# A change to a kernel

A Trainium2 kernel in Tile for eight cores. Each change is traced through the code before it is run; then its result is given, and at the end why.

## The inputs

From the reference program:

~~~python
D_MODEL = 2048
BATCH = 1
SEQ = 512
DEPTH = 1
D_MIX = D_MODEL
D_SGU = D_MIX // 2
D_NA = D_MIX - D_SGU
SGU_CHUNK = 128
SGU_GROUP = 128
SGU_GROUPS = D_SGU // SGU_GROUP
NA_HEAD_DIM = 64
NA_HEADS = D_NA // NA_HEAD_DIM
GRID_W = 64
NA_KH_MAX = 8
NA_KW = 16
NA_QC = 16
NA_KC = NA_QC + NA_KW
IN_SPLITS = (D_SGU, 2 * D_SGU, 3 * D_SGU, 3 * D_SGU + D_NA, 3 * D_SGU + 2 * D_NA, 3 * D_SGU + 3 * D_NA)
D_IN = 3 * D_SGU + 4 * D_NA
DEEPNORM_ALPHA = (2 * DEPTH) ** 0.25
DEEPNORM_BETA = (8 * DEPTH) ** -0.25
ADA_SCALE = 0.1
LN_EPS = 1e-5
kernel_name = "hybrid_sgu_natten_deepnorm_adaln"
_first_inputs = setup_float32
_narrow_inputs = setup_float32
_drawn_inputs = setup_float32
def setup_float32(seed: int = 0) -> dict:
    key = jax.random.key(0)
    ks = jax.random.split(key, 14)
    f32 = jnp.float32
    n = lambda k, s: jax.random.normal(k, s, f32)
    return {
        "x": n(ks[0], (BATCH, SEQ, D_MODEL)),
        "c": n(ks[1], (BATCH, D_MODEL)),
        "w_ada": n(ks[2], (DEPTH, D_MODEL, 3 * D_MODEL)) * (D_MODEL ** -0.5) * ADA_SCALE,
        "b_ada": n(ks[3], (DEPTH, 3 * D_MODEL)) * 0.01,
        "w_in": n(ks[4], (DEPTH, D_MODEL, D_IN)) * (D_MODEL ** -0.5),
        "sgu_norm_g": 1.0 + 0.02 * n(ks[5], (DEPTH, D_SGU)),
        "sgu_norm_b": 0.02 * n(ks[6], (DEPTH, D_SGU)),
        "w_spatial": n(ks[7], (DEPTH, SGU_GROUPS, SGU_CHUNK, SGU_CHUNK)) * (SGU_CHUNK ** -0.5),
        "b_spatial": 1.0 + 0.02 * n(ks[8], (DEPTH, SGU_GROUPS, SGU_CHUNK)),
        "rpb": 0.1 * n(ks[9], (DEPTH, NA_HEADS, 2 * NA_KH_MAX - 1, 2 * NA_KW - 1)),
        "w_out": n(ks[10], (DEPTH, D_MIX, D_MODEL)) * (D_MIX ** -0.5) * DEEPNORM_BETA,
        "ln_g": 1.0 + 0.02 * n(ks[11], (DEPTH, D_MODEL)),
        "ln_b": 0.02 * n(ks[12], (DEPTH, D_MODEL)),
    }
def setup_float32(seed=0):
    import zlib
    import numpy as np
    out = dict(_first_inputs(seed))
    spreads = {}
    factors = {'b_ada': 8.0,
     'sgu_norm_g': 8.0,
     'sgu_norm_b': 8.0,
     'b_spatial': 8.0,
     'rpb': 8.0,
     'ln_g': 2.905,
     'ln_b': 2.906}
    for name, (base, spread) in spreads.items():
        noise = np.random.default_rng([zlib.crc32(name.encode()), seed]).standard_normal(out[name].shape)
        drawn = base * np.exp(spread * noise) if base else spread * noise
        out[name] = __import__('jax').numpy.asarray(drawn.astype(out[name].dtype))
    for name, factor in factors.items():
        out[name] = (out[name] * factor).astype(out[name].dtype)
    return out
def setup_float32(seed=0):
    out = dict(_narrow_inputs(seed))
    wider = {'sgu_norm_g': 5.23,
     'sgu_norm_b': 5.03,
     'b_spatial': 5.85,
     'rpb': 4.42,
     'ln_g': 3.27,
     'ln_b': 3.27}
    for name, times in wider.items():
        mean = out[name].mean()
        out[name] = (mean + times * (out[name] - mean)).astype(out[name].dtype)
    return out
def setup_float32(seed=0):
    import zlib
    import numpy as np
    out = dict(_drawn_inputs(seed))
    spreads = {}
    factors = {}
    for name, (base, spread) in spreads.items():
        noise = np.random.default_rng([zlib.crc32(name.encode()), seed]).standard_normal(out[name].shape)
        drawn = base * np.exp(spread * noise) if base else spread * noise
        out[name] = __import__('jax').numpy.asarray(drawn.astype(out[name].dtype))
    for name, factor in factors.items():
        out[name] = (out[name] * factor).astype(out[name].dtype)
    return out
def setup_inputs():
    return {k: jnp.asarray(v).astype(jnp.bfloat16) for k, v in setup_float32(0).items()}
~~~

## The kernel

This version passes the check below. Lines that stand in the diff are not repeated here, as marked.

~~~python
import ml_dtypes
# ... lines 2 to 7 stand in the diff
ALU = mybir.AluOpType
AX = mybir.AxisListType
ALL = [list(range(8))]
NT = 512
KT = 16
ALPHA = 2.0 ** 0.25
EPS = 1e-5
BAND = (0, 64, 192, 256)
def input_shard_spec():
    eight = ("core_a", "core_b", "hbm")
    return {
        "x": (None, eight, None),
        "sgu_norm_g": (None, eight),
        "sgu_norm_b": (None, eight),
        "w_spatial": (None, eight, None, None),
        "b_spatial": (None, eight, None),
        "rpb": (None, eight, None, None),
        "w_out": (None, None, eight),
        "ln_g": (None, eight),
        "ln_b": (None, eight),
    }
def _window_mask():
    m = np.zeros((128, 3, 32), np.float32)
    for p in range(128):
        qc = (p // 64) * 8 + 7 - p % 8
        for t, (q0, band) in enumerate(((0, 0), (16, 8), (48, 32))):
            start = min(max(q0 + qc - 8, 0), 48)
            for kc in range(32):
                col = band + kc
                if not (start <= col < start + 16):
                    m[p, t, kc] = 1e30
    return m.reshape(128, 96).astype(ml_dtypes.bfloat16)
def _pair_mean():
    m = np.zeros((128, 128), np.float32)
    for p in range(128):
        m[p, p % 64] = m[p, 64 + p % 64] = 0.5
    return m
def kernel(tc, ins, outs):
    nc = tc.nc
    out = outs[0]
    x = ins["x"][0]
    w_ada = ins["w_ada"][0]
    w_in = ins["w_in"][0]
    w_out = ins["w_out"][0]
    b_ada = ins["b_ada"]
    ident_d = nc.inline_tensor(np.eye(128, dtype=np.float32).astype(ml_dtypes.bfloat16), name="ident_c")
    mask_d = nc.inline_tensor(_window_mask(), name="mask_c")
    pair_d = nc.inline_tensor(_pair_mean(), name="pair_c")
    rpb_pad = nc.dram_tensor("rpb_pad", [1024], BF)
    rpb_exp = nc.dram_tensor("rpb_exp", [2, 16, 15, 48], BF)
    with (
        tc.sbuf_pool(name="sb", bufs=1) as sb,
        tc.psum_pool(name="ps", bufs=1) as ps,
    ):
# ... lines 62 to 128 stand in the diff
    mv = sb.tile([128, 2], F32, name="xmv")
    nc.vector.bn_aggr(out=mv[:], in_=st[:].rearrange("p a b -> p (a b)"))
# ... lines 131 to 136 stand in the diff
    nc.vector.scalar_tensor_tensor(out=nv[:], in0=xm[:, 0:1], scalar=xm[:, 0:1], in1=xm[:, 1:2], op0=ALU.mult, op1=ALU.subtract)
    ve = sb.tile([128, 1], F32, name="ve")
# ... lines 139 to 150 stand in the diff
                nc.tensor.matmul(pa[:, jj:jj + 1], lhsT=ada_sb[q][:, t, 128 * jj:128 * jj + 128], rhs=sc[:, 16 + t:17 + t], start=t == 0, stop=t == 7, skip_group_check=True)
# ... lines 152 to 157 stand in the diff
        sh = sb.tile([128, 2, 2], F32, name=f"sh_{q}")
        nc.vector.tensor_tensor(out=sh[:], in0=mv4[:, :, 0, 0, :], in1=mv4[:, :, 0, 1, :], op=ALU.add)
        hq = sb.tile([128, 4, 64], BF, name=f"hq{q}")
        for i in range(4):
            kt = 4 * q + i
            src = xT[:, kt % 8, kt // 8, :]
            a, b = s1[:, i // 2, i % 2:i % 2 + 1], sh[:, i // 2, i % 2:i % 2 + 1]
            if i % 2:
                nc.scalar.activation(hq[:, i, :], src, ACT.Identity, scale=a, bias=b)
            else:
                nc.vector.tensor_scalar(out=hq[:, i, :], in0=src, scalar1=a, scalar2=b, op0=ALU.mult, op1=ALU.add)
# ... lines 169 to 218 stand in the diff
    def blocked(ap):
        return ap.rearrange("p (c r x) -> p c r x", r=8, c=8)
    qT = sb.tile([128, NT], BF, name="qT")
    kTt = sb.tile([128, NT], BF, name="kTt")
    vbT = sb.tile([128, NT], BF, name="vbT")
# ... lines 224 to 284 stand in the diff
        nc.vector.bn_stats(out=vst[:, n, :], in_=gv[:, n, :])
        nc.vector.bn_aggr(out=vmv[:, n, :], in_=vst[:, n, :])
# ... lines 287 to 299 stand in the diff
    b2 = sb.tile([128, 128], F32, name="b2")
# ... lines 301 to 373 stand in the diff
~~~

## The check

Each version is built for the chip and then run in the instruction-level simulator with its race detector on. The run must end, and the outputs must be finite and agree with the reference within bounds. A version can fail by a data race, a semaphore race, a deadlock, NaN or inf, wrong values, a read of memory that it has not written, or a refusal by the build. The simulator fills memory that was never written with NaN and refuses most reads of bytes that still belong to an earlier tile. Tile gives a tile its slot at its first write; tiles of one tag take their slots in the order in which the code first writes them, while other ready work may be reordered; a deadlock over slots is found when the kernel is built.

## Change 1, to the kernel above

~~~diff
--- before.py
+++ after.py
@@ -2,6 +2,8 @@
 import numpy as np
 import concourse.bass as bass
 from concourse import mybir
+from concourse.libnrt import PhysicalAddress
+from concourse.replica_groups import get_dma_mask_from_physical, logical_to_physical_core_id
 F32 = mybir.dt.float32
 BF = mybir.dt.bfloat16
 ACT = mybir.ActivationFunctionType
@@ -62,67 +64,105 @@
         mod = [sb.tile([128, 8, 2], F32, name=f"mod{q}") for q in range(4)]
         hall = [sb.tile([128, 8, 256], BF, name=f"hall{q}") for q in range(4)]
         xr_all = sb.tile([64, 8, 256], BF, name="xr_all")
-        ya_all = sb.tile([128, 8, NT], BF, name="ya_all")
-        yb_all = [sb.tile([128, 8, 128], BF, name=f"yb_all{t}") for t in range(4)]
+        yb_all = sb.tile([128, 8, NT], BF, name="yb_all")
+        ya_all = [sb.tile([128, 8, 128], BF, name=f"ya_all{t}") for t in range(4)]
         zall = [sb.tile([128, 8, 6], F32, name=f"zall{t}") for t in range(4)]
         oall = [sb.tile([128, 8, 256], BF, name=f"oall{t}") for t in range(4)]
-        landing = [*mod, *hall, xr_all, ya_all, *yb_all, *zall, *oall]
+        landing = [*mod, *hall, xr_all, *ya_all, yb_all, *zall, *oall]
         with tc.collective(replica_groups=ALL, shared_outs=[t[:] for t in landing], sems=len(landing)) as cc:
             slot = {id(t): cc.sems[i] for i, t in enumerate(landing)}
+            def deliver(parts):
+                for arm in tc.SwitchCoreId([mybir.EngineType.Pool], n=512):
+                    rank = arm.logical % 8
+                    first = arm.logical - rank
+                    pa = PhysicalAddress.from_phys(logical_to_physical_core_id(first, arm.node_id_4, trn_type="TRN2"), node_id=arm.node_id_4)
+                    mask = get_dma_mask_from_physical(arm.pa.phys, pa.phys)
+                    for dst, src in parts:
+                        cc.remote_dma(dst[:, rank, :], src, remote_sem=slot[id(dst)], pid=pa.pnc, routing_id=pa.rid, dma_engine_mask=mask)
+                    if rank == 0:
+                        for dst, src in parts:
+                            total = sum(
+                                get_dma_mask_from_physical(logical_to_physical_core_id(first + r, arm.node_id_4, trn_type="TRN2"), pa.phys).bit_count()
+                                for r in range(8)
+                            )
+                            cc.wait_inc(slot[id(dst)], total, acquire=[dst[:]])
             def gather(dst, src, **how):
                 how = how or {"repeat": "R p f -> S p R f"}
                 n = cc.remote_dma_broadcast_einops(dst[:], src, remote_sem=slot[id(dst)], **how)
                 cc.wait_inc(slot[id(dst)], n, acquire=[dst[:]])
                 return cc.last_trigger
-            _body(tc, nc, sb, ps, gather, ins, out, x, w_ada, w_in, w_out, b_ada, ident_d, mask_d, pair_d,
+            _body(tc, nc, sb, ps, gather, deliver, ins, out, x, w_ada, w_in, w_out, b_ada, ident_d, mask_d, pair_d,
                   rpb_pad, rpb_exp, mod, hall, xr_all, ya_all, yb_all, zall, oall)
-def _body(tc, nc, sb, ps, gather, ins, out, x, w_ada, w_in, w_out, b_ada, ident_d, mask_d, pair_d,
+def _body(tc, nc, sb, ps, gather, deliver, ins, out, x, w_ada, w_in, w_out, b_ada, ident_d, mask_d, pair_d,
           rpb_pad, rpb_exp, mod, hall, xr_all, ya_all, yb_all, zall, oall):
+    E = mybir.EngineType
+    with tc.manual_schedule(engines={E.PE, E.Activation, E.DVE, E.Pool, E.SP}):
+        pid, o = _front(tc, nc, sb, ps, gather, ins, out, x, w_ada, w_in, w_out, b_ada, ident_d, mask_d, pair_d,
+                        rpb_pad, rpb_exp, mod, hall, xr_all, ya_all, yb_all, zall)
+    deliver([(oall[t], o[t][:]) for t in range(4)])
+    with tc.If(pid == 0):
+        for t in range(4):
+            nc.sync.dma_start(out=out[0, 128 * t:128 * t + 128, :], in_=oall[t][:].rearrange("p a f -> p (a f)"))
+def _front(tc, nc, sb, ps, gather, ins, out, x, w_ada, w_in, w_out, b_ada, ident_d, mask_d, pair_d,
+           rpb_pad, rpb_exp, mod, hall, xr_all, ya_all, yb_all, zall):
+    paced = []
+    def load(dst, src, ns):
+        ins = nc.sync.dma_start(out=dst, in_=src)
+        ahead = 0
+        for j in range(len(paced) - 1, -1, -1):
+            if ahead >= 2600:
+                tc.add_manual_dep(ins.ins, paced[j][0].ins.name, mybir.DependencyInfo(mybir.DependencyClass.Sync, mybir.DependencyReason.DATA), reason="pace")
+                break
+            ahead += paced[j][1]
+        paced.append((ins, ns))
+    def row(ap):
+        return ap.rearrange("(o f) -> o f", o=1)
     xs = sb.tile([128, 1024], BF, name="xs")
     nc.scalar.dma_start(out=xs[0:64, :], in_=x[:, 0:1024])
     nc.sync.dma_start(out=xs[64:128, :], in_=x[:, 1024:2048])
     pid = nc.sync.partition_id()
     pair, half = pid // 2, pid % 2
     comp, kp = pair % 2, pair // 2
-    c_sb = sb.tile([128, 24], BF, name="c_sb")
-    c_v = ins["c"][0].rearrange("(p t) -> p t", p=128)
-    nc.sync.dma_start(out=c_sb[:, 16:24], in_=c_v[:, bass.ds(half * 8, 8)])
-    nc.scalar.dma_start(out=c_sb[:, 0:16], in_=c_v)
-    pairm = sb.tile([128, 128], F32, name="pairm")
-    nc.scalar.dma_start(out=pairm[:], in_=pair_d[:, :])
-    ident = sb.tile([128, 128], BF, name="ident")
-    nc.scalar.dma_start(out=ident[:], in_=ident_d[:, :])
     ada_v = w_ada.rearrange("(p t) c -> p t c", p=128)
     ada_sb = [sb.tile([128, 8, 256], BF, name=f"ada{q}") for q in range(4)]
     acol = comp * 2048 + kp * 256
     bada = sb.tile([128, 4, 2], BF, name="bada")
     def load_ada(q):
-        return nc.sync.dma_start(out=ada_sb[q][:], in_=ada_v[:, bass.ds(half * 8, 8), bass.ds(acol + q * 512, 256)])
+        load(ada_sb[q][:], ada_v[:, bass.ds(half * 8, 8), bass.ds(acol + q * 512, 256)], 1560)
     w_v = w_in.rearrange("(t p) c -> p t c", p=128)
     SEG = {"u": 0, "v": 1, "za": 2, "q": 3, "k": 4, "vb": 5, "zb": 6}
     w_sb = {s: sb.tile([128, KT, 128], BF, name=f"w_{s}") for s in SEG}
     def load_w(s, lo, hi):
-        nc.sync.dma_start(out=w_sb[s][:, lo:hi, :], in_=w_v[:, lo:hi, bass.ds(pid * 128 + SEG[s] * 1024, 128)])
+        load(w_sb[s][:, lo:hi, :], w_v[:, lo:hi, bass.ds(pid * 128 + SEG[s] * 1024, 128)], 182 * (hi - lo))
     load_ada(0)
+    pairm = sb.tile([128, 128], F32, name="pairm")
+    nc.scalar.dma_start(out=pairm[:], in_=pair_d[:, :])
+    ident = sb.tile([128, 128], BF, name="ident")
+    nc.scalar.dma_start(out=ident[:], in_=ident_d[:, :])
+    c_sb = sb.tile([128, 24], BF, name="c_sb")
+    c_v = ins["c"][0].rearrange("(p t) -> p t", p=128)
+    nc.scalar.dma_start(out=c_sb[:, 0:16], in_=c_v)
+    nc.sync.dma_start(out=c_sb[:, 16:24], in_=c_v[:, bass.ds(half * 8, 8)])
+    load_ada(1)
     for q in range(4):
         nc.sync.dma_start(out=bada[:, q, :], in_=b_ada[0, bass.ds(acol + q * 512, 256)].rearrange("(j p) -> p j", j=2))
-    load_ada(1)
     FIRST = ("q", "k", "vb", "v")
     for q in range(4):
         for s in FIRST:
             load_w(s, 4 * q, 4 * q + 4)
         if q < 2:
             load_ada(q + 2)
+    zeros = sb.tile([1, 64], BF, name="zeros")
+    nc.gpsimd.memset(zeros[:], 0.0)
+    nc.gpsimd.dma_start(out=row(rpb_pad[32:962]), in_=row(ins["rpb"][0].rearrange("h a b -> (h a b)")))
+    nc.gpsimd.dma_start(out=row(rpb_pad[0:32]), in_=zeros[:, 0:32])
+    nc.gpsimd.dma_start(out=row(rpb_pad[962:1024]), in_=zeros[:, 0:62])
     mhalf = sb.tile([128, 4], F32, name="mhalf")
     nc.vector.memset(mhalf[:], -0.5)
     ones = sb.tile([128, 128], BF, name="ones")
     nc.vector.memset(ones[:], 1.0)
-    tc_ = sb.tile([128, 24], F32, name="tanh_c")
-    nc.scalar.activation(tc_[:], c_sb[:], ACT.Tanh, scale=0.5)
-    sc_f = sb.tile([128, 24], F32, name="sc_f")
-    nc.vector.scalar_tensor_tensor(out=sc_f[:], in0=tc_[:], scalar=1.0, in1=c_sb[:], op0=ALU.add, op1=ALU.mult)
-    sc = sb.tile([128, 24], BF, name="sc")
-    nc.vector.tensor_scalar(out=sc[:], in0=sc_f[:], scalar1=0.5, scalar2=None, op0=ALU.mult)
+    eps_t = sb.tile([128, 1], F32, name="eps_t")
+    nc.vector.memset(eps_t[:], EPS / (ALPHA * ALPHA))
     st = sb.tile([128, 2, 6], F32, name="xst")
     for j in range(2):
         nc.vector.bn_stats(out=st[:, j, :], in_=xs[:, 512 * j:512 * j + 512])
@@ -131,6 +171,12 @@
     nc.vector.scalar_tensor_tensor(out=mv[:, 1:2], in0=mv[:, 0:1], scalar=mv[:, 0:1], in1=mv[:, 1:2], op0=ALU.mult, op1=ALU.add)
     pm = ps.tile([128, 2], F32, name="pm", tag="s", bufs=2)
     nc.tensor.matmul(pm[:], lhsT=pairm[:], rhs=mv[:], start=True, stop=True)
+    tc_ = sb.tile([128, 24], F32, name="tanh_c")
+    nc.scalar.activation(tc_[:], c_sb[:], ACT.Tanh, scale=0.5)
+    sc_f = sb.tile([128, 24], F32, name="sc_f")
+    nc.vector.scalar_tensor_tensor(out=sc_f[:], in0=tc_[:], scalar=1.0, in1=c_sb[:], op0=ALU.add, op1=ALU.mult)
+    sc = sb.tile([128, 24], BF, name="sc")
+    nc.vector.tensor_scalar(out=sc[:], in0=sc_f[:], scalar1=0.5, scalar2=None, op0=ALU.mult)
     xm = sb.tile([128, 2], F32, name="xm")
     nc.vector.tensor_copy(xm[:], pm[:])
     nv = sb.tile([128, 1], F32, name="nv")
@@ -139,12 +185,7 @@
     nc.vector.tensor_scalar(out=ve[:], in0=nv[:], scalar1=-1.0, scalar2=EPS, op0=ALU.mult, op1=ALU.add)
     xrs = sb.tile([128, 1], F32, name="xrs")
     nc.gpsimd.tensor_tensor(out=xrs[:], in0=ve[:], in1=mhalf[:, 0:1], op=ALU.pow)
-    xh = sb.tile([128, 1024], BF, name="xh")
-    nc.vector.tensor_scalar(out=xh[:], in0=xs[:], scalar1=xm[:, 0:1], scalar2=xrs[:], op0=ALU.subtract, op1=ALU.mult)
-    xT = ps.tile([128, 8, 2, 64], BF, name="xT", tag="t", bufs=2)
-    for j in range(8):
-        nc.tensor.transpose(xT[:, j, :, :].rearrange("p a b -> p (a b)"), xh[:, 128 * j:128 * j + 128], ident[:])
-    for q in range(4):
+    def modulation(q):
         pa = ps.tile([128, 2], F32, name="pa", tag="s", bufs=2)
         for jj in range(2):
             for t in range(8):
@@ -152,6 +193,13 @@
         mine = sb.tile([128, 2], F32, name=f"mod_mine{q}")
         nc.vector.scalar_tensor_tensor(out=mine[:], in0=bada[:, q, :], scalar=0.5, in1=pa[:], op0=ALU.mult, op1=ALU.add)
         gather(mod[q], mine[:])
+    modulation(0)
+    xh = sb.tile([128, 1024], BF, name="xh")
+    nc.vector.tensor_scalar(out=xh[:], in0=xs[:], scalar1=xm[:, 0:1], scalar2=xrs[:], op0=ALU.subtract, op1=ALU.mult)
+    xT = ps.tile([128, 8, 2, 64], BF, name="xT", tag="t", bufs=2)
+    for j in range(8):
+        nc.tensor.transpose(xT[:, j, :, :].rearrange("p a b -> p (a b)"), xh[:, 128 * j:128 * j + 128], ident[:])
+    def modulate(q):
         mv4 = mod[q][:].rearrange("p (k c h) j -> p k c h j", k=2, c=2)
         s1 = sb.tile([128, 2, 2], F32, name=f"s1_{q}")
         nc.vector.scalar_tensor_tensor(out=s1[:], in0=mv4[:, :, 1, 0, :], scalar=1.0, in1=mv4[:, :, 1, 1, :], op0=ALU.add, op1=ALU.add)
@@ -169,50 +217,71 @@
         gather(hall[q], hq[:].rearrange("p k t -> p (k t)"))
     def hT(kt):
         return hall[kt // 4][:, :, 64 * (kt % 4):64 * (kt % 4) + 64]
-    zeros = sb.tile([1, 64], BF, name="zeros")
-    nc.gpsimd.memset(zeros[:], 0.0)
-    nc.gpsimd.dma_start(out=rpb_pad[0:32].rearrange("(o f) -> o f", o=1), in_=zeros[:, 0:32])
-    nc.gpsimd.dma_start(out=rpb_pad[962:1024].rearrange("(o f) -> o f", o=1), in_=zeros[:, 0:62])
-    nc.gpsimd.dma_start(out=rpb_pad[32:962].rearrange("(o f) -> o f", o=1), in_=ins["rpb"][0].rearrange("h a b -> (h a b)").rearrange("(o f) -> o f", o=1))
+    acc = {s: ps.tile([128, NT], F32, name=f"p{s}", tag="acc", bufs=4) for s in FIRST}
+    def first(q, segs):
+        for s in segs:
+            for kt in range(4 * q, 4 * q + 4):
+                nc.tensor.matmul(acc[s][:], lhsT=w_sb[s][:, kt, :], rhs=hT(kt), start=kt == 0, stop=kt == KT - 1)
+    mask = sb.tile([128, 3, 32], BF, name="mask")
+    nc.scalar.dma_start(out=mask[:], in_=mask_d[:, :].rearrange("p (t c) -> p t c", t=3))
+    wsp = sb.tile([128, 128], BF, name="wsp")
+    nc.scalar.dma_start(out=wsp[:], in_=ins["w_spatial"][0, 0])
+    modulate(0)
+    modulation(1)
     wide = [sb.tile([128, 8, 48], BF, name=f"wide{h}") for h in range(2)]
     for h in range(2):
         nc.gpsimd.dma_start(out=rpb_exp[h], in_=bass.AP(tensor=rpb_pad, offset=32 + h * 465 - 16, ap=[[1, 16], [31, 15], [1, 48]]))
+    modulate(1)
+    first(0, ("q", "k"))
+    modulation(2)
+    first(0, ("vb", "v"))
+    modulate(2)
+    for h in range(2):
         for b in range(2):
             src = bass.AP(tensor=rpb_exp, offset=(h * 16 + 8 * (1 - b)) * 720, ap=[[48, 8], [720, 8], [1, 384]])
             nc.gpsimd.dma_start(out=wide[h][64 * b:64 * b + 64], in_=src)
-    mask = sb.tile([128, 3, 32], BF, name="mask")
-    nc.gpsimd.dma_start(out=mask[:], in_=mask_d[:, :].rearrange("p (t c) -> p t c", t=3))
-    wsp = sb.tile([128, 128], BF, name="wsp")
-    nc.gpsimd.dma_start(out=wsp[:], in_=ins["w_spatial"][0, 0])
+    first(1, ("q",))
+    modulation(3)
+    first(1, ("k", "vb", "v"))
+    modulate(3)
     bsp = sb.tile([1, 128], BF, name="bsp")
     nc.gpsimd.dma_start(out=bsp[:], in_=ins["b_spatial"][0])
     sg = sb.tile([128, 1], BF, name="sg")
     nc.gpsimd.dma_start(out=sg[:], in_=ins["sgu_norm_g"][0].rearrange("(p o) -> p o", o=1))
     sbb = sb.tile([128, 128], BF, name="sbb")
     nc.gpsimd.dma_start(out=sbb[:], in_=ins["sgu_norm_b"][0:1, :].broadcast_to([128, 128]))
+    lng = sb.tile([128, 256], BF, name="lng")
+    nc.gpsimd.dma_start(out=lng[:], in_=ins["ln_g"][0:1, :].broadcast_to([128, 256]))
+    lnb = sb.tile([128, 256], BF, name="lnb")
+    nc.gpsimd.dma_start(out=lnb[:], in_=ins["ln_b"][0:1, :].broadcast_to([128, 256]))
     load_w("u", 0, 8)
     load_w("u", 8, 16)
+    load_w("zb", 0, 8)
+    load_w("zb", 8, 16)
+    gate_sb = sb.tile([128, KT, 256], BF, name="gate")
+    bgate = sb.tile([128, 2], BF, name="bgate")
+    nc.sync.dma_start(out=bgate[:], in_=b_ada[0, bass.ds(pid * 256 + 4096, 256)].rearrange("(j p) -> p j", j=2))
+    for i in range(2):
+        load(gate_sb[:, 8 * i:8 * i + 8, :], ada_v[:, 8 * i:8 * i + 8, bass.ds(pid * 256 + 4096, 256)], 1560)
     load_w("za", 0, 8)
     load_w("za", 8, 16)
-    gate_sb = sb.tile([128, KT, 256], BF, name="gate")
-    nc.sync.dma_start(out=gate_sb[:], in_=ada_v[:, :, bass.ds(pid * 256 + 4096, 256)])
-    bgate = sb.tile([128, 2], BF, name="bgate")
-    nc.sync.dma_start(out=bgate[:], in_=b_ada[0, bass.ds(pid * 256 + 4096, 256)].rearrange("(j p) -> p j", j=2))
-    load_w("zb", 0, 8)
-    load_w("zb", 8, 16)
     wo_sb = sb.tile([128, KT, 256], BF, name="wo")
-    nc.sync.dma_start(out=wo_sb[:], in_=w_out.rearrange("(t p) c -> p t c", p=128))
+    wo_v = w_out.rearrange("(t p) c -> p t c", p=128)
+    for i in (1, 0):
+        load(wo_sb[:, 8 * i:8 * i + 8, :], wo_v[:, 8 * i:8 * i + 8, :], 1560)
     x64 = sb.tile([64, 8, 256], BF, name="x64")
     nc.sync.dma_start(out=x64[:], in_=x.rearrange("t (s f) -> t s f", s=8))
-    gather(xr_all, x64[:], rearrange="R p S f -> S p R f")
-    lng = sb.tile([128, 256], BF, name="lng")
-    nc.sync.dma_start(out=lng[:], in_=ins["ln_g"][0:1, :].broadcast_to([128, 256]))
-    lnb = sb.tile([128, 256], BF, name="lnb")
-    nc.sync.dma_start(out=lnb[:], in_=ins["ln_b"][0:1, :].broadcast_to([128, 256]))
-    acc = {s: ps.tile([128, NT], F32, name=f"p{s}", tag="acc", bufs=4) for s in FIRST}
-    for kt in range(KT):
-        for s in FIRST:
-            nc.tensor.matmul(acc[s][:], lhsT=w_sb[s][:, kt, :], rhs=hT(kt), start=kt == 0, stop=kt == KT - 1)
+    first(2, FIRST)
+    bm = sb.tile([128, 2, 3, 256], BF, name="bm")
+    for h in range(2):
+        for t, off in enumerate((16, 8, 0)):
+            nc.vector.tensor_tensor(
+                out=bm[:, h, t, :].rearrange("p (k r x) -> p k r x", k=4, r=8),
+                in0=mask[:, t, :].rearrange("p (k o x) -> p k o x", k=4, o=1).broadcast_to([128, 4, 8, 8]),
+                in1=wide[h][:, :, off:off + 32].rearrange("p r (k x) -> p k r x", k=4),
+                op=ALU.subtract,
+            )
+    first(3, FIRST)
     pq, pk, pvb, pv = (acc[s] for s in FIRST)
     def blocks(ap):
         return ap.rearrange("p (r c x) -> p c r x", r=8, c=8)
@@ -224,61 +293,96 @@
     nc.scalar.activation(blocked(qT[:])[:, :, ::-1, ::-1], blocks(pq[:]), ACT.Copy, scale=-0.125)
     nc.vector.tensor_copy(blocked(kTt[:]), blocks(pk[:]))
     nc.scalar.activation(blocked(vbT[:]), blocks(pvb[:]), ACT.Copy, scale=0.5)
+    vb = sb.tile([128, 7, 128], BF, name="vb")
+    gvT = sb.tile([128, NT], BF, name="gvT")
+    patt = ps.tile([128, NT], F32, name="patt", tag="acc", bufs=4)
+    UNITS = ((0, 0), (0, 1), (1, 0), (1, 1))
+    s_ps, s_sb, mx, p_sb, sm, pT = {}, {}, {}, {}, {}, {}
+    def scores(n):
+        pr, h = UNITS[n]
+        s_ps[n] = ps.tile([128, 2, 256], F32, name="s_ps", tag="s", bufs=2)
+        s_sb[n] = sb.tile([128, 2, 256], F32, name="s_sb", tag="s_sb", bufs=2)
+        mx[n] = sb.tile([128, 2], F32, name="mx", tag="mx", bufs=2)
+        p_sb[n] = sb.tile([128, 2, 256], BF, name="p_sb", tag="p_sb", bufs=2)
+        sm[n] = sb.tile([128, 2], F32, name="sm", tag="sm", bufs=2)
+        for i in range(2):
+            cb = 2 * pr + i
+            nc.tensor.matmul(s_ps[n][:, i, :], lhsT=qT[64 * h:64 * h + 64, 128 * cb:128 * cb + 128], rhs=kTt[64 * h:64 * h + 64, BAND[cb]:BAND[cb] + 256], start=True, stop=True, skip_group_check=True)
+        for i in range(2):
+            t = (0, 1, 1, 2)[2 * pr + i]
+            nc.vector.tensor_tensor_reduce(out=s_sb[n][:, i, :], in0=s_ps[n][:, i, :], in1=bm[:, h, t, :], scale=1.0, scalar=3e38, op0=ALU.add, op1=ALU.min, accum_out=mx[n][:, i:i + 1])
+            nc.scalar.activation(p_sb[n][:, i, :], s_sb[n][:, i, :], ACT.Exp, scale=-1.0, bias=mx[n][:, i:i + 1], accum_out=sm[n][:, i:i + 1])
+    def normalise(n):
+        rsm = sb.tile([128, 2], F32, name="rsm", tag="rsm", bufs=2)
+        nc.vector.reciprocal(rsm[:], sm[n][:])
+        for i in range(2):
+            nc.vector.tensor_scalar(out=p_sb[n][:, i, :], in0=p_sb[n][:, i, :], scalar1=rsm[:, i:i + 1], scalar2=None, op0=ALU.mult)
+    def turn(n):
+        tp = ps.tile([128, 4, 128], BF, name="tpp", tag="t", bufs=2)
+        for i in range(2):
+            for j in range(2):
+                nc.tensor.transpose(tp[:, 2 * i + j, :], p_sb[n][:, i, 128 * j:128 * j + 128], ident[:])
+        pT[n] = sb.tile([128, 4, 128], BF, name="pT", tag="pT", bufs=2)
+        nc.scalar.copy(pT[n][:], tp[:])
+    def values(n):
+        pr, h = UNITS[n]
+        for i in range(2):
+            cb = 2 * pr + i
+            for j in range(2):
+                nc.tensor.matmul(patt[64 * h:64 * h + 64, 128 * cb:128 * cb + 128], lhsT=vb[:, BAND[cb] // 64 + 2 * j, 64 * h:64 * h + 64], rhs=pT[n][:, 2 * i + j, :], start=j == 0, stop=j == 1, skip_group_check=True)
+    def project(dst, s, lo, hi):
+        for kt in range(lo, hi):
+            nc.tensor.matmul(dst[:], lhsT=w_sb[s][:, kt, :], rhs=hT(kt), start=kt == 0, stop=kt == KT - 1)
+    scores(0)
+    scores(1)
     vtp = ps.tile([128, 7, 128], BF, name="vtp", tag="t", bufs=2)
     for i in range(7):
         nc.tensor.transpose(vtp[:, i, :], vbT[:, 64 * i:64 * i + 128], ident[:])
-    vb = sb.tile([128, 7, 128], BF, name="vb")
     nc.vector.tensor_copy(vb[:], vtp[:])
-    gvT = sb.tile([128, NT], BF, name="gvT")
-    bm = sb.tile([128, 2, 3, 256], BF, name="bm")
-    for h in range(2):
-        for t, off in enumerate((16, 8, 0)):
-            for k in range(4):
-                nc.gpsimd.tensor_tensor(
-                    out=bm[:, h, t, 64 * k:64 * k + 64].rearrange("p (r x) -> p r x", r=8),
-                    in0=mask[:, t:t + 1, 8 * k:8 * k + 8].broadcast_to([128, 8, 8]),
-                    in1=wide[h][:, :, off + 8 * k:off + 8 * k + 8],
-                    op=ALU.subtract,
-                )
-    patt = ps.tile([128, NT], F32, name="patt", tag="acc", bufs=4)
-    for pr in range(2):
-        for h in range(2):
-            s_ps = ps.tile([128, 2, 256], F32, name="s_ps", tag="s", bufs=2)
-            s_sb = sb.tile([128, 2, 256], F32, name="s_sb", tag="s_sb", bufs=2)
-            mx = sb.tile([128, 2], F32, name="mx", tag="mx", bufs=2)
-            p_sb = sb.tile([128, 2, 256], BF, name="p_sb", tag="p_sb", bufs=2)
-            sm = sb.tile([128, 2], F32, name="sm", tag="sm", bufs=2)
-            rsm = sb.tile([128, 2], F32, name="rsm", tag="rsm", bufs=2)
-            for i in range(2):
-                cb = 2 * pr + i
-                t = (0, 1, 1, 2)[cb]
-                nc.tensor.matmul(s_ps[:, i, :], lhsT=qT[64 * h:64 * h + 64, 128 * cb:128 * cb + 128], rhs=kTt[64 * h:64 * h + 64, BAND[cb]:BAND[cb] + 256], start=True, stop=True, skip_group_check=True)
-            for i in range(2):
-                t = (0, 1, 1, 2)[2 * pr + i]
-                nc.vector.tensor_tensor_reduce(out=s_sb[:, i, :], in0=s_ps[:, i, :], in1=bm[:, h, t, :], scale=1.0, scalar=3e38, op0=ALU.add, op1=ALU.min, accum_out=mx[:, i:i + 1])
-                nc.scalar.activation(p_sb[:, i, :], s_sb[:, i, :], ACT.Exp, scale=-1.0, bias=mx[:, i:i + 1], accum_out=sm[:, i:i + 1])
-            nc.vector.reciprocal(rsm[:], sm[:])
-            for i in range(2):
-                nc.vector.tensor_scalar(out=p_sb[:, i, :], in0=p_sb[:, i, :], scalar1=rsm[:, i:i + 1], scalar2=None, op0=ALU.mult)
-            tp = ps.tile([128, 4, 128], BF, name="tpp", tag="t", bufs=2)
-            for i in range(2):
-                for j in range(2):
-                    nc.tensor.transpose(tp[:, 2 * i + j, :], p_sb[:, i, 128 * j:128 * j + 128], ident[:])
-            pT = sb.tile([128, 4, 128], BF, name="pT", tag="pT", bufs=2)
-            nc.vector.tensor_copy(pT[:], tp[:])
-            for i in range(2):
-                cb = 2 * pr + i
-                for j in range(2):
-                    nc.tensor.matmul(patt[64 * h:64 * h + 64, 128 * cb:128 * cb + 128], lhsT=vb[:, BAND[cb] // 64 + 2 * j, 64 * h:64 * h + 64], rhs=pT[:, 2 * i + j, :], start=j == 0, stop=j == 1, skip_group_check=True)
+    pu = ps.tile([128, NT], F32, name="pu", tag="acc", bufs=4)
+    project(pu, "u", 0, 8)
+    gather(xr_all, x64[:], rearrange="R p S f -> S p R f")
+    normalise(0)
+    turn(0)
+    scores(2)
+    normalise(1)
+    project(pu, "u", 8, 14)
+    turn(1)
+    scores(3)
+    project(pu, "u", 14, 16)
+    values(0)
+    pzb = ps.tile([128, NT], F32, name="pzb", tag="acc", bufs=4)
+    project(pzb, "zb", 0, 4)
+    normalise(2)
+    turn(2)
+    values(1)
+    project(pzb, "zb", 4, 10)
+    normalise(3)
+    turn(3)
+    values(2)
+    twp = ps.tile([128, 128], BF, name="twp", tag="s", bufs=2)
+    nc.tensor.transpose(twp[:], wsp[:], ident[:])
+    wsT = sb.tile([128, 128], BF, name="wsT")
+    nc.vector.tensor_copy(wsT[:], twp[:])
+    project(pzb, "zb", 10, 14)
+    values(3)
+    nc.scalar.activation(gvT[:], pv[:], ACT.Gelu)
+    gu = sb.tile([128, NT], F32, name="gu")
+    nc.scalar.activation(gu[:], pu[:], ACT.Gelu)
     att = sb.tile([128, NT], F32, name="att")
-    nc.scalar.copy(blocks(att[:]), blocked(patt[:])[:, :, ::-1, ::-1])
-    nc.scalar.activation(gvT[:], pv[:], ACT.Gelu)
-    pu = ps.tile([128, NT], F32, name="pu", tag="acc", bufs=4)
-    for kt in range(KT):
-        nc.tensor.matmul(pu[:], lhsT=w_sb["u"][:, kt, :], rhs=hT(kt), start=kt == 0, stop=kt == KT - 1)
+    nc.vector.tensor_copy(blocks(att[:]), blocked(patt[:])[:, :, ::-1, ::-1])
+    project(pzb, "zb", 14, 16)
     gv = ps.tile([128, 4, 128], BF, name="gv", tag="t", bufs=2)
     for n in range(4):
         nc.tensor.transpose(gv[:, n, :], gvT[:, 128 * n:128 * n + 128], ident[:])
+    tzb = sb.tile([128, NT], F32, name="tzb")
+    nc.scalar.activation(tzb[:], pzb[:], ACT.Tanh, scale=0.5)
+    nc.vector.scalar_tensor_tensor(out=tzb[:], in0=tzb[:], scalar=1.0, in1=pzb[:], op0=ALU.add, op1=ALU.mult)
+    yb = sb.tile([128, NT], BF, name="yb")
+    nc.vector.tensor_tensor(out=yb[:], in0=tzb[:], in1=att[:], op=ALU.mult)
+    gather(yb_all, yb[:])
+    pza = ps.tile([128, NT], F32, name="pza", tag="acc", bufs=4)
+    project(pza, "za", 0, 4)
     vst = sb.tile([128, 4, 6], F32, name="vst")
     vmv = sb.tile([128, 4, 2], F32, name="vmv")
     for n in range(4):
@@ -287,13 +391,6 @@
     vrs = sb.tile([128, 4], F32, name="vrs")
     nc.vector.tensor_scalar(out=vrs[:], in0=vmv[:, :, 1], scalar1=EPS, scalar2=None, op0=ALU.add)
     nc.gpsimd.tensor_tensor(out=vrs[:], in0=vrs[:], in1=mhalf[:], op=ALU.pow)
-    vh = sb.tile([128, 4, 128], BF, name="vh")
-    for n in range(4):
-        nc.vector.tensor_scalar(out=vh[:, n, :], in0=gv[:, n, :], scalar1=vmv[:, n, 0:1], scalar2=vrs[:, n:n + 1], op0=ALU.subtract, op1=ALU.mult)
-    twp = ps.tile([128, 128], BF, name="twp", tag="t", bufs=2)
-    nc.tensor.transpose(twp[:], wsp[:], ident[:])
-    wsT = sb.tile([128, 128], BF, name="wsT")
-    nc.vector.tensor_copy(wsT[:], twp[:])
     pb2 = ps.tile([128, 128], F32, name="pb2", tag="s", bufs=2)
     nc.tensor.matmul(pb2[:], lhsT=sbb[:], rhs=wsT[:], start=True, stop=False)
     nc.tensor.matmul(pb2[:], lhsT=ones[0:1, :], rhs=bsp[:], start=False, stop=True)
@@ -301,73 +398,87 @@
     nc.vector.tensor_scalar(out=b2[:], in0=pb2[:], scalar1=0.5, scalar2=None, op0=ALU.mult)
     sgh = sb.tile([128, 1], F32, name="sgh")
     nc.vector.tensor_scalar(out=sgh[:], in0=sg[:], scalar1=0.5, scalar2=None, op0=ALU.mult)
-    gu = sb.tile([128, NT], F32, name="gu")
-    nc.scalar.activation(gu[:], pu[:], ACT.Gelu)
-    pza = ps.tile([128, NT], F32, name="pza", tag="acc", bufs=4)
-    for kt in range(KT):
-        nc.tensor.matmul(pza[:], lhsT=w_sb["za"][:, kt, :], rhs=hT(kt), start=kt == 0, stop=kt == KT - 1)
-    psv = ps.tile([128, 4, 128], F32, name="psv", tag="acc", bufs=4)
-    for n in range(4):
-        nc.tensor.matmul(psv[:, n, :], lhsT=vh[:, n, :], rhs=wsT[:], start=True, stop=True, skip_group_check=True)
-    su = sb.tile([128, NT], F32, name="su")
-    for n in range(4):
-        nc.vector.scalar_tensor_tensor(out=su[:, 128 * n:128 * n + 128], in0=psv[:, n, :], scalar=sgh[:], in1=b2[:], op0=ALU.mult, op1=ALU.add)
-    nc.vector.tensor_tensor(out=su[:], in0=su[:], in1=gu[:], op=ALU.mult)
-    tza = sb.tile([128, NT], F32, name="tza")
-    nc.scalar.activation(tza[:], pza[:], ACT.Tanh, scale=0.5)
-    nc.vector.scalar_tensor_tensor(out=tza[:], in0=tza[:], scalar=1.0, in1=pza[:], op0=ALU.add, op1=ALU.mult)
-    ya = sb.tile([128, NT], BF, name="ya")
-    nc.vector.tensor_tensor(out=ya[:], in0=tza[:], in1=su[:], op=ALU.mult)
-    gather(ya_all, ya[:])
-    pzb = ps.tile([128, NT], F32, name="pzb", tag="acc", bufs=4)
-    for kt in range(KT):
-        nc.tensor.matmul(pzb[:], lhsT=w_sb["zb"][:, kt, :], rhs=hT(kt), start=kt == 0, stop=kt == KT - 1)
-    for t in range(4):
-        sl = slice(128 * t, 128 * t + 128)
-        tzb = sb.tile([128, 128], F32, name=f"tzb{t}")
-        nc.scalar.activation(tzb[:], pzb[:, sl], ACT.Tanh, scale=0.5)
-        nc.vector.scalar_tensor_tensor(out=tzb[:], in0=tzb[:], scalar=1.0, in1=pzb[:, sl], op0=ALU.add, op1=ALU.mult)
-        ybt = sb.tile([128, 128], BF, name=f"yb{t}")
-        nc.vector.tensor_tensor(out=ybt[:], in0=tzb[:], in1=att[:, sl], op=ALU.mult)
-        gather(yb_all[t], ybt[:])
     pg = ps.tile([128, 2], F32, name="pg", tag="s", bufs=2)
     for jj in range(2):
         for t in range(KT):
             nc.tensor.matmul(pg[:, jj:jj + 1], lhsT=gate_sb[:, t, 128 * jj:128 * jj + 128], rhs=sc[:, t:t + 1], start=t == 0, stop=t == KT - 1, skip_group_check=True)
     gt = sb.tile([128, 2], F32, name="gt")
     nc.vector.scalar_tensor_tensor(out=gt[:], in0=bgate[:], scalar=1.0, in1=pg[:], op0=ALU.add, op1=ALU.add)
+    gb = [sb.tile([128, 128], BF, name=f"gb{jj}") for jj in range(2)]
+    for jj in range(2):
+        nc.vector.tensor_scalar(out=gb[jj][:], in0=ones[:], scalar1=gt[:, jj:jj + 1], scalar2=1.0 / ALPHA, op0=ALU.mult, op1=ALU.mult)
+    vh = sb.tile([128, 4, 128], BF, name="vh")
+    for n in range(4):
+        nc.vector.tensor_scalar(out=vh[:, n, :], in0=gv[:, n, :], scalar1=vmv[:, n, 0:1], scalar2=vrs[:, n:n + 1], op0=ALU.subtract, op1=ALU.mult)
+    project(pza, "za", 4, 10)
     pgt = ps.tile([128, 256], F32, name="pgt", tag="s", bufs=2)
     for jj in range(2):
-        gb = sb.tile([128, 128], BF, name=f"gb{jj}")
-        nc.vector.tensor_scalar(out=gb[:], in0=ones[:], scalar1=gt[:, jj:jj + 1], scalar2=1.0 / ALPHA, op0=ALU.mult, op1=ALU.mult)
-        nc.tensor.matmul(pgt[:, 128 * jj:128 * jj + 128], lhsT=gb[:], rhs=ident[:], start=True, stop=True, skip_group_check=True)
+        nc.tensor.matmul(pgt[:, 128 * jj:128 * jj + 128], lhsT=gb[jj][:], rhs=ident[:], start=True, stop=True, skip_group_check=True)
     gtb = sb.tile([128, 256], BF, name="gtb")
-    nc.vector.tensor_copy(gtb[:], pgt[:])
-    for t in range(KT):
+    nc.scalar.copy(gtb[:], pgt[:])
+    psv = ps.tile([128, 4, 128], F32, name="psv", tag="acc", bufs=4)
+    for n in range(4):
+        nc.tensor.matmul(psv[:, n, :], lhsT=vh[:, n, :], rhs=wsT[:], start=True, stop=True, skip_group_check=True)
+    for t in range(8, 16):
         nc.vector.tensor_tensor(out=wo_sb[:, t, :], in0=wo_sb[:, t, :], in1=gtb[:], op=ALU.mult)
-    po = [ps.tile([128, 2, 256], F32, name=f"po{i}", tag="acc", bufs=4) for i in range(2)]
-    for i in range(2):
+    su = sb.tile([128, NT], F32, name="su")
+    for n in range(4):
+        nc.vector.scalar_tensor_tensor(out=su[:, 128 * n:128 * n + 128], in0=psv[:, n, :], scalar=sgh[:], in1=b2[:], op0=ALU.mult, op1=ALU.add)
+    nc.vector.tensor_tensor(out=su[:], in0=su[:], in1=gu[:], op=ALU.mult)
+    for t in range(8):
+        nc.gpsimd.tensor_tensor(out=wo_sb[:, t, :], in0=wo_sb[:, t, :], in1=gtb[:], op=ALU.mult)
+    project(pza, "za", 10, 16)
+    for t in range(4):
+        sl = slice(128 * t, 128 * t + 128)
+        tza = sb.tile([128, 128], F32, name=f"tza{t}")
+        nc.scalar.activation(tza[:], pza[:, sl], ACT.Tanh, scale=0.5)
+        nc.vector.scalar_tensor_tensor(out=tza[:], in0=tza[:], scalar=1.0, in1=pza[:, sl], op0=ALU.add, op1=ALU.mult)
+        yat = sb.tile([128, 128], BF, name=f"ya{t}")
+        nc.vector.tensor_tensor(out=yat[:], in0=tza[:], in1=su[:, sl], op=ALU.mult)
+        gather(ya_all[t], yat[:])
+    po = {}
+    def residual(t):
+        po[t] = ps.tile([128, 256], F32, name=f"po{t}", tag="acc", bufs=4)
         for b in range(2):
-            nc.tensor.matmul(po[i][64 * b:64 * b + 64, :, :], lhsT=ident[0:64, 0:64], rhs=xr_all[:, 4 * i + b:4 * i + b + 3:2, :], start=True, stop=False, skip_group_check=True)
-    for t in range(4):
-        z = po[t // 2][:, t % 2, :]
+            nc.tensor.matmul(po[t][64 * b:64 * b + 64, :], lhsT=ident[0:64, 0:64], rhs=xr_all[:, 2 * t + b, :], start=True, stop=False, skip_group_check=True)
+    def out_b(t):
         for r in range(8):
-            nc.tensor.matmul(z, lhsT=ya_all[:, r, 128 * t:128 * t + 128], rhs=wo_sb[:, r, :], start=False, stop=False, skip_group_check=True)
-    for t in range(4):
-        z = po[t // 2][:, t % 2, :]
+            nc.tensor.matmul(po[t][:], lhsT=yb_all[:, r, 128 * t:128 * t + 128], rhs=wo_sb[:, 8 + r, :], start=False, stop=False, skip_group_check=True)
+    def out_a(t):
         for r in range(8):
-            nc.tensor.matmul(z, lhsT=yb_all[t][:, r, :], rhs=wo_sb[:, 8 + r, :], start=False, stop=r == 7, skip_group_check=True)
+            nc.tensor.matmul(po[t][:], lhsT=ya_all[t][:, r, :], rhs=wo_sb[:, r, :], start=False, stop=r == 7, skip_group_check=True)
+    def stats(t):
         zst = sb.tile([128, 6], F32, name=f"zst{t}")
-        nc.vector.bn_stats(out=zst[:], in_=z)
+        nc.vector.bn_stats(out=zst[:], in_=po[t][:])
         gather(zall[t], zst[:])
+    o = {}
+    def finish(t):
         zmv = sb.tile([128, 2], F32, name=f"zmv{t}")
         nc.vector.bn_aggr(out=zmv[:], in_=zall[t][:].rearrange("p a b -> p (a b)"))
+        zsd = sb.tile([128, 1], F32, name=f"zsd{t}")
+        nc.scalar.activation(zsd[:], zmv[:, 1:2], ACT.Sqrt, bias=eps_t[:])
+        zn = sb.tile([128, 256], F32, name=f"zn{t}")
+        nc.vector.scalar_tensor_tensor(out=zn[:], in0=po[t][:], scalar=zmv[:, 0:1], in1=lng[:], op0=ALU.subtract, op1=ALU.mult)
         zrs = sb.tile([128, 1], F32, name=f"zrs{t}")
-        nc.vector.tensor_scalar(out=zrs[:], in0=zmv[:, 1:2], scalar1=EPS / (ALPHA * ALPHA), scalar2=None, op0=ALU.add)
-        nc.gpsimd.tensor_tensor(out=zrs[:], in0=zrs[:], in1=mhalf[:, 0:1], op=ALU.pow)
-        zn = sb.tile([128, 256], F32, name=f"zn{t}")
-        nc.vector.scalar_tensor_tensor(out=zn[:], in0=z, scalar=zmv[:, 0:1], in1=lng[:], op0=ALU.subtract, op1=ALU.mult)
-        o = sb.tile([128, 256], BF, name=f"o{t}")
-        nc.vector.scalar_tensor_tensor(out=o[:], in0=zn[:], scalar=zrs[:], in1=lnb[:], op0=ALU.mult, op1=ALU.add)
-        gather(oall[t], o[:])
-        nc.sync.dma_start(out=out[0, 128 * t:128 * t + 128, :], in_=oall[t][:].rearrange("p a f -> p (a f)"))
+        nc.vector.reciprocal(zrs[:], zsd[:])
+        o[t] = sb.tile([128, 256], BF, name=f"o{t}")
+        nc.vector.scalar_tensor_tensor(out=o[t][:], in0=zn[:], scalar=zrs[:], in1=lnb[:], op0=ALU.mult, op1=ALU.add)
+    for t in range(4):
+        residual(t)
+    out_b(0)
+    out_b(1)
+    out_a(0)
+    stats(0)
+    out_b(2)
+    out_a(1)
+    stats(1)
+    finish(0)
+    out_b(3)
+    out_a(2)
+    stats(2)
+    finish(1)
+    out_a(3)
+    stats(3)
+    finish(2)
+    finish(3)
+    return pid, o
~~~

### Trace

**1. Hunks, in order.**
- Imports: `PhysicalAddress`, the DMA-mask helper and the core-id helper.
- Landing tiles: `yb_all` becomes one [128,8,512] tile and `ya_all` becomes four [128,8,128] tiles. New `deliver`; `_body` splits into `_front` (under `manual_schedule` on five engines) plus a tail; a new `load` adds pacing.
- Head: DMA reorder, new `eps_t`, tanh of `c` moved later, `modulation(q)`/`modulate(q)` split out.
- Middle: `first(q, segs)` by quarters; `bm` moves from Pool to DVE; gate and wo loads are halved.
- Attention: `scores`, `normalise`, `turn`, `values`, interleaved with `project`. Tags "s", "t", "acc", "s_sb", "mx", "p_sb", "sm", "rsm", "pT".
- Gating: zb before za, ya in four pieces, wo scaling split between DVE and Pool.
- Output: four `po{t}` banks, Sqrt plus reciprocal in place of pow, sends to core 0 only.

**2. Space.** PSUM stays at "s" 2, "t" 2, "acc" 4, which is 8 banks of 2 KiB. In SBUF the ya/yb swap is even: one 8 KiB tile and four 2 KiB tiles per partition on both sides. `tzb` and `tza` trade shapes evenly. `eps_t` is the small growth, so the sum is skipped.

**3. Does tag "acc" deadlock under a fixed engine order?** First writes run pq, pk, pvb, pv, pu, patt, pzb, pza, psv, po0 to po3. `patt` is named before `pu`, but `project(pu, "u", 0, 8)` writes before `values(0)`, so pu gets the earlier slot.
- pu needs the pq slot, freed by the `qT` activation. patt needs pk, freed by the `kTt` copy. pzb needs pvb, freed by the `vbT` activation. All three reads stand before `scores(0)`.
- pza needs pv, freed by `nc.scalar.activation(gvT[:], pv[:], ACT.Gelu)`, which stands before `project(pza, "za", 0, 4)` and needs no later PE work.
- psv takes pu, freed by `gu`. po0 takes patt, freed by the `att` copy. po1 takes pzb, freed by the `tzb` product.
- po2 takes psv, freed by `su`; po3 takes pza, freed by the t=3 `tza` product. `residual` comes after all of these, and none of the readers waits for a residual matmul. No cycle.

**4. Tag "s".** The order is pm, pa0 to pa3, s_ps0 to s_ps3, twp, pb2, pg, pgt. pa1 waits for the `xm` copy, which DVE issues before `mine0`. pa2 waits for mine0, and pa3 for mine1. s_ps2 waits for the two reductions of unit 0; PE reaches it after `turn(0)`, which already needs them. twp waits for unit 2's reductions, pb2 for unit 3's, pg for the `wsT` copy and pgt for `b2`. Each reader precedes the new writer in the code.

**5. Tag "t".** xT is held until `modulate(3)`; vtp takes the second slot. tp0 takes xT's, which is free by then. tp1 takes vtp's, freed by the `vb` copy, which DVE issues before `normalise(0)`. tp2 waits for the `pT[0]` copy on ScalarE. ScalarE runs exp(0), exp(1), pT0 copy, exp(2), pT1 copy, exp(3). The pT0 copy needs only turn(0)'s transposes, which PE issues before `scores(2)`. gv takes tp2's slot after the pT2 copy.

**6. SBUF rotation of two.** For n=2: `p_sb[2]` needs the transposes of turn(0); `sm[2]` needs the reciprocal of normalise(0); both stand before `scores(2)`. `pT[2]` needs `values(0)`, which stands before `turn(2)`. For n=3: `p_sb[3]` needs turn(1), issued just before `scores(3)`; `pT[3]` needs `values(1)`, before `turn(3)`. Old tiles are not read again afterwards: `values(0)` reads pT[0] before pT[2]'s copy. Closed.

**7. Cross-core cycles.** DVE stops in `modulate(0)` until mod0 arrives, with mine1 behind it. mod0 needs only every core's mine0, which precedes. `first(0, ("q","k"))` holds PE for hall0 before `modulation(2)`; hall0 needs mod0 only. `vh` needs the Pool pow behind `gather(yb_all)`; even if that gather blocked Pool until arrival, yb needs only attention and pzb, both earlier on every core. The zall gathers likewise follow in one order on all cores.

**8. Pacing.** `load` adds a Sync dependency from the new load to one at least 2600 ns of listed work back, e.g. ada3 on an earlier w piece. The earlier loads fill fresh tiles and wait for nothing later. The argument order is new instruction, then the earlier one's name. Closed if that names the dependent first, as the tuple order here suggests; no printed line contradicts it.

**9. Is `bm` on DVE the same array?** Output index 64k+8r+x takes `mask[t, 8k+x] - wide[h][r, off+8k+x]`. The old loop over k wrote exactly that. Free dims are 4, 8, 8, three dims; both inputs start at partition 0 in SBUF, so the two-quadrant hang on the Trainium skill's VectorE page does not arise. All six writes precede `scores(0)`.

**10. Are the bias table's bytes written first?** rpb_pad gets [32:962], [0:32] and [962:1024], covering 1024. Both `rpb_exp[h]` writes now precede all four wide reads per the code, so each read still has its producer earlier, and Tile has those accesses to order.

**11. Projections.** The pieces of u are 0-8, 8-14, 14-16; of zb 0-4, 4-10, 10-14, 14-16; of za 0-4, 4-10, 10-16. `start` falls at kt 0 and `stop` at kt 15. Other groups between the pieces sit in other banks, so `first_mm` cannot clear these bits; by the Trainium skill's PSUM page a clear covers one bank and the quadrants written. In patt, j=0 starts and j=1 follows at once, on the same columns.

**12. Output banks.** `residual(t)` starts partitions 0-63 from row block 2t and 64-127 from 2t+1. For t=3 that is 6 and 7; the old slice 4i+b+2k gives the same. It sets the bits on 256 columns in all four quadrants. `out_b(t)` adds yb with wo rows 8 to 15, `out_a(t)` adds ya with rows 0 to 7 and stops at r=7. Both halves of wo are loaded and scaled by `gtb`, t 8-15 on DVE and 0-7 on Pool, all in SBUF. `stats(t)` follows the stop.

**13. Normalisation.** `zsd = sqrt(var + EPS/ALPHA²)` uses `eps_t`, set by memset at the head, then a VectorE reciprocal; this equals the old power of -0.5. Sqrt is approximate, but the measured errors on the skill's ScalarE page are far below bf16 rounding.

**14. Delivery.** Every rank sends `o[t]` into `dst[:, rank, :]`, so core 0's eight columns are filled by ranks 0 to 7 without overlap. Each t has its own semaphore, unused elsewhere. Core 0 waits for the sum of `bit_count` over eight masks, computed by the same function as the senders' masks. All increments are needed for the total, so no partial set meets it. `acquire=[dst[:]]` marks oall[t] before the store. Other ranks never read oall, since the store is under `tc.If(pid == 0)`.

**15. Only core 0 writes `out`.** Would the others leave NaN that is checked? Whether every core's copy is compared is not printed. `pid` is a sync-engine value and the If holds only sync DMAs, so that branch has its operand. These two points remain open but show no failure in the printed lines.

**16. Weighing.** No slot cycle, unwritten read or changed value was found. The riskiest new access is core 0's read of `oall[t]`, closed by `cc.wait_inc(slot[id(dst)], total, acquire=[dst[:]])`. What remains is the remote-send API and the single writer of `out`. The forecast is a pass.

Verdict before the run: it passes the check (chance of passing: 72 in 100).

### Result

The version passed the check.

## Why change 1 passed

A near version read memory that it had not written, or went out of bounds:

~~~text
concourse.bass_interp.WorkerFailure: Worker process crashed during simulation: 2 (exit code 1), 3 (exit code 1), 4 (exit code 1), 5 (exit code 1), 6 (exit code 1), 7 (exit code 1), 8 (exit code 1)
Worker 2 raised RuntimeError: Attempt to read data for sbuf tensor oall0_118 (id: 24) accessed memory that's uninitialized
(The other workers' errors are in this exception's `raised`, and on stderr.)
~~~

From that version to this one:

~~~diff
--- before.py
+++ after.py
@@ -98,8 +98,12 @@
     E = mybir.EngineType
     with tc.manual_schedule(engines={E.PE, E.Activation, E.DVE, E.Pool, E.SP}):
-        _front(tc, nc, sb, ps, gather, deliver, ins, out, x, w_ada, w_in, w_out, b_ada, ident_d, mask_d, pair_d,
-               rpb_pad, rpb_exp, mod, hall, xr_all, ya_all, yb_all, zall, oall)
-def _front(tc, nc, sb, ps, gather, deliver, ins, out, x, w_ada, w_in, w_out, b_ada, ident_d, mask_d, pair_d,
-           rpb_pad, rpb_exp, mod, hall, xr_all, ya_all, yb_all, zall, oall):
+        pid, o = _front(tc, nc, sb, ps, gather, ins, out, x, w_ada, w_in, w_out, b_ada, ident_d, mask_d, pair_d,
+                        rpb_pad, rpb_exp, mod, hall, xr_all, ya_all, yb_all, zall)
+    deliver([(oall[t], o[t][:]) for t in range(4)])
+    with tc.If(pid == 0):
+        for t in range(4):
+            nc.sync.dma_start(out=out[0, 128 * t:128 * t + 128, :], in_=oall[t][:].rearrange("p a f -> p (a f)"))
+def _front(tc, nc, sb, ps, gather, ins, out, x, w_ada, w_in, w_out, b_ada, ident_d, mask_d, pair_d,
+           rpb_pad, rpb_exp, mod, hall, xr_all, ya_all, yb_all, zall):
     paced = []
     def load(dst, src, ns):
@@ -478,5 +482,3 @@
     finish(2)
     finish(3)
-    deliver([(oall[t], o[t][:]) for t in range(4)])
-    for t in range(4):
-        nc.sync.dma_start(out=out[0, 128 * t:128 * t + 128, :], in_=oall[t][:].rearrange("p a f -> p (a f)"))
+    return pid, o
~~~

The easiest place to break is the read of `oall[t]` on cores that receive nothing. In `deliver` every core sends to the one core `first`, which has rank 0, so only that core's `oall[t]` is ever written. Only there is the count announced: `if rank == 0:` guards `cc.wait_inc(slot[id(dst)], total, acquire=[dst[:]])`.

Two lines keep the read right. `with tc.If(pid == 0):` lets only that core store `oall[t]`, and `acquire=[dst[:]]` makes that later store wait for the full count. The announcement executes nothing itself; the store is what waits. It stands after the arms have joined, where it waits for the largest count that any arm announced, and the join brings the other arms up to that count. A core that receives nothing is therefore not held at such a store: without the `tc.If` it would go on to read its unwritten tile.

The near version ran the stores unconditionally: `for t in range(4):` followed by `nc.sync.dma_start(out=out[0, ...` with no `tc.If`. Workers 2 to 8 crashed, and worker 2 names `oall0_118` as uninitialized. Seven listed workers out of eight, with worker 1 absent, fits ranks 1 to 7 reading tiles nobody wrote. The rule is the check's: a version can fail by a read of memory that it has not written.

The same edit moved `deliver` and the stores out of `_front`, hence out of `manual_schedule`. The message does not show that this mattered; the move alone was not run. The original kernel was protected because its broadcasts, `gather(oall[t], o[:])`, filled every core's tile.

On a chip. No chip run of this version is shown, and a pass in the simulator leaves that open.

The trace in hindsight. The forecast was right. Step 14 decided it: all ranks send into core 0's columns, only core 0 announces the count, and the others never read `oall` because of the `tc.If`. Step 15 asked whether the other cores' unwritten `out` is compared; the pass shows that leaving it to core 0 is accepted here. The pass also fits the argument order that step 8 assumed: reversed, an earlier load would wait for a later one of the same sync queue. Recounted: the "acc" order in step 3, the 1024 elements in step 10, the `project` ranges in step 11, row blocks 6 and 7 in step 12. One detail of step 8 is false: the four w pieces before ada3 list 4 x 728 = 2912 ns and three only 2184, so ada3 is paced on ada2 and not on an earlier w piece; the conclusion stands, since ada2 is an earlier load too. Step 2 is incomplete: besides `eps_t`, the four [128, 1] tiles `zsd{t}` are new, which is also small. Step 8 rested partly on a guess, and step 14's mask count on helper functions whose bodies are not printed.

To carry over. When a broadcast to all cores becomes a send to one core, check that every later read of the landing tile runs only on that core and waits on the count announced with that tile in `acquire`.
